# A change to a kernel

A Trainium2 kernel in Tile. Each change is traced through the code before it is run; then its result is given, and at the end why.

## The inputs

From the reference program:

~~~python
D_MODEL = 1024
BATCH = 1
SEQ = 256
DEPTH = 2
GRID_W = 64
CTX_LEN = 256
EPS = 1e-6
MLSTM_HEADS = 8
MLSTM_DQK = 64
MLSTM_DV = 64
MLSTM_CONV = 3
MLSTM_CHUNK = 64
DIFF_HEADS = 4
DIFF_DQK = 64
DIFF_DV = 128
ROPE_BASE = 10000.0
Q_BLOCK = 128
CONV_WIDTH = 31
D_FF = 2816
N_EXPERTS = 8
TOP_K = 2
D_FF_EXPERT = 2816
MOE_BLOCK = 128
MQK = MLSTM_HEADS * MLSTM_DQK
MV = MLSTM_HEADS * MLSTM_DV
MG = 4 * MLSTM_HEADS
DQK = DIFF_HEADS * 2 * DIFF_DQK
DVW = DIFF_HEADS * DIFF_DV
OFF_MQ = 0
OFF_MK = OFF_MQ + MQK
OFF_MV = OFF_MK + MQK
OFF_MO = OFF_MV + MV
OFF_MG = OFF_MO + MV
OFF_DQ = OFF_MG + MG
OFF_DK = OFF_DQ + DQK
OFF_DV = OFF_DK + DQK
IN0_WIDTH = OFF_DV + DVW
MIX0_WIDTH = MV + DVW
kernel_name = 'hybrid_mlstm_diffattn_conformer_moe_dit'
F32 = jnp.float32
~~~

The reference program's inputs, by name, type and shape:

~~~text
x: float32 [1, 256, 1024]
c: float32 [1, 1024]
ctx: float32 [1, 256, 1024]
c_ctx: float32 [1024]
l0_mod_w: float32 [1024, 6144]
l0_mod_b: float32 [6144]
l0_mix_pre_g: float32 [1024]
l0_mix_post_g: float32 [1024]
l0_w_in: float32 [1024, 3616]
l0_mlstm_gate_b: float32 [32]
l0_mlstm_conv_w: float32 [3, 1024]
l0_mlstm_norm_g: float32 [512]
l0_lambda_q1: float32 [64]
l0_lambda_k1: float32 [64]
l0_lambda_q2: float32 [64]
l0_lambda_k2: float32 [64]
l0_diff_norm_g: float32 [512]
l0_w_out: float32 [1024, 1024]
l0_ffn_pre_g: float32 [1024]
l0_ffn_post_g: float32 [1024]
l0_ffn_w1: float32 [1024, 2816]
l0_ffn_w3: float32 [1024, 2816]
l0_ffn_w2: float32 [2816, 1024]
l1_mod_w: float32 [1024, 6144]
l1_mod_b: float32 [6144]
l1_mix_pre_g: float32 [1024]
l1_mix_post_g: float32 [1024]
l1_conv_pw1_w: float32 [1024, 2048]
l1_conv_pw1_b: float32 [2048]
l1_conv_dw_w: float32 [31, 1024]
l1_conv_dw_b: float32 [1024]
l1_conv_ln_g: float32 [1024]
l1_conv_ln_b: float32 [1024]
l1_conv_pw2_w: float32 [1024, 1024]
l1_conv_pw2_b: float32 [1024]
l1_ffn_pre_g: float32 [1024]
l1_ffn_post_g: float32 [1024]
l1_router_w: float32 [1024, 8]
l1_moe_w1: float32 [8, 1024, 2816]
l1_moe_w3: float32 [8, 1024, 2816]
l1_moe_w2: float32 [8, 2816, 1024]
~~~

## The kernel

This version passes the check below. Parts that the changes do not touch are left out, as marked.

~~~python
import math
from contextlib import ExitStack
import numpy as np
import concourse.bass as bass
import concourse.tile as tile
from concourse import mybir
from concourse._compat import with_exitstack
F32 = mybir.dt.float32
F32R = mybir.dt.float32r
I32 = mybir.dt.int32
U32 = mybir.dt.uint32
AF = mybir.ActivationFunctionType
ALU = mybir.AluOpType
AX = mybir.AxisListType
P = 128
D = 1024
KT = D // P
T = 256
TT = T // P
S = 512
DFF = 2816
NE = 8
EPS = 1e-6
NEG = -1.0e30
LAM_INIT = 0.8 - 0.6 * math.exp(-0.3 * 0)
UW = 2048
HW = T + 32
NV = 2
# ... lines 29 to 45 left out
CST, CST_W = _const_layout()
CST_A = CST["cos"][0]
CST_B = CST["mask"][0]
def _constants():
    c = np.zeros((P, CST_W), np.float32)
    def put(n, a):
        o, w = CST[n]
        c[: a.shape[0], o : o + w] = a
# ... lines 54 to 59 left out
    inv = (f32(10000.0) ** (-np.arange(0, 32, 2, dtype=f32) / f32(32))).astype(f32)
# ... lines 61 to 87 left out
COL, COL_W = _col_layout()
def _columns(i):
    c = np.zeros((P, COL_W), np.float32)
    def put(n, a):
        o, w = COL[n]
        c[: a.shape[0], o : o + w] = a
    def v(a):
        a = np.asarray(a).reshape(-1)
        return a.reshape(-1, P).T
# ... lines 97 to 122 left out
    def add(key, a):
        idx[key] = len(us)
        us.append(np.asarray(a).reshape(P, -1))
    def wst(w, c0):
        return w[:, c0 : c0 + 256].reshape(KT, P, 2, P).transpose(1, 2, 0, 3)
    def wst8(w, c0):
        return w[:, c0 : c0 + 256].reshape(KT, P, 256).transpose(1, 0, 2)
    def tst(w, k0, c0, n=512):
        nk = UW // n
        return w[k0 * P : (k0 + nk) * P, c0 : c0 + n].reshape(nk, P, n).transpose(1, 0, 2)
# ... lines 133 to 183 left out
def build(ctx: ExitStack, tc: tile.TileContext, d, unit, dbg=None):
    nc = tc.nc
    dbg = dbg or (lambda *a: None)
    sb = ctx.enter_context(tc.tile_pool(name="sb", bufs=1))
    ps = ctx.enter_context(tc.tile_pool(name="ps", bufs=4, space=bass.MemoryType.PSUM))
    ctr = [0]
    def nm(s):
        ctr[0] += 1
        return f"{s}_{ctr[0]}"
# ... lines 193 to 195 left out
    RING = {"raw": 4, "whi": 4, "wlo": 4}
    pos_ = {"raw": 0, "whi": 0, "wlo": 0}
    def tl(shape, tag, dt=F32, bufs=1):
        pool = sb
        for n, tags in (("l0", L0), ("l1", L1)):
            if tag in tags:
                pool, bufs = pools[n], tags[tag]
        return pool.tile(shape, dt, tag=tag, name=nm(tag), bufs=RING.get(tag, bufs))
    HW_ = UW // 2
    def ring(tag, dt=F32, w=UW):
        n2 = L1[tag + "2"] if "l1" in pools else 0
        q = pos_[tag] % (RING[tag] + n2)
        pos_[tag] += 1
        return tl([P, w], tag if q < RING[tag] else tag + "2", dt)
    def open_pool(n):
        pools[n] = tc.tile_pool(name=n, bufs=1)
        guard = pools[n]
        pools[n] = guard.__enter__()
        return guard
    def pm(tag="mm"):
        return ps.tile([P, 512], F32, tag=tag, name=nm(tag))
    V, A, G, PE = nc.vector, nc.scalar, nc.gpsimd, nc.tensor
    def mm(out, lhsT, rhs, start, stop):
        PE.matmul(out, lhsT, rhs, start=start, stop=stop)
    def f(ap):
        return ap.bitcast(F32)
    guard = open_pool("l0")
    xt = tl([P, TT, D], "x")
# ... lines 224 to 233 left out
    def late_loads():
        nc.sync.dma_start(cst2, d["cst"][:, CST_A:CST_B])
        nc.sync.dma_start(mask0, d["cst"][:, CST_B:])
    def K(n, a=0, b=None):
        o, w = CST[n]
        src, o = (cst, o) if o < CST_A else (cst2, o - CST_A)
        return src[:, o + a : o + (w if b is None else b)]
    def C(n, a=0, b=None):
        o, w = COL[n]
        return col[:, o + a : o + (w if b is None else b)]
    ident = K("ident")
# ... lines 245 to 249 left out
    room = []
    def raw(key, src=None):
        src = d["w"][unit[key]] if src is None else src
        tag = room.pop(0) if room else "raw"
        if tag == "xn":
            t = [tl([P, HW_], tag, bufs=2) for _ in range(2)]
            for q in range(2):
                nc.sync.dma_start(t[q], src[:, HW_ * q : HW_ * q + HW_])
            return t
        t = ring("raw") if tag == "raw" else tl([P, UW], tag)
        nc.sync.dma_start(t, src)
        return t[:, :HW_], t[:, HW_:]
    pre = {}
    def split(key, tag=None):
        if key in pre:
            return pre.pop(key)
        return halves(raw(key), tag)
    def ready(*keys):
        for k in keys:
            pre[k] = split(k)
    def half(r, q, room=None):
        cq = slice(HW_ * q, HW_ * q + HW_)
        rq = r[q]
        if room is None:
            hi = ring("whi", F32R, HW_)
            lo = ring("wlo", F32R, HW_)
        else:
            hi, lo = (t[:, cq] for t in room)
        A.copy(hi, rq)
        V.tensor_tensor(lo, rq, f(hi), ALU.subtract)
        return hi, lo
    def halves(r, tag=None):
        room = None if tag is None else [tl([P, UW], tag, F32R) for _ in range(2)]
        return [half(r, q, room) for q in range(2)]
    class Ahead:
        def __init__(self, keys):
            self.todo = [(k, q) for k in keys for q in range(2)]
            self.have = {}
        def step(self, n=1):
            for k, q in self.todo[:n]:
                if (k, q) in self.have:
                    continue
                if q == 0:
                    self.r = raw(k)
                self.have[k, q] = half(self.r, q)
            del self.todo[:n]
        def get(self, k, q):
            while (k, q) not in self.have:
                self.step()
            return self.have.pop((k, q))
    def by_k(half, n):
        return [t.rearrange("p (k c) -> p k c", k=n) for t in half]
    def hilo(src, hi, lo):
        A.copy(hi, src)
        V.tensor_tensor(lo, src, f(hi), ALU.subtract)
# ... lines 305 to 307 left out
    def modulation_input():
        A.activation(sct, C("c", 0, 16), AF.Tanh, scale=0.5)
        V.tensor_scalar(sct, sct, 1.0, 0.5, ALU.add, ALU.mult)
        V.tensor_tensor(sc, sct, C("c", 0, 16), ALU.mult)
        V.tensor_copy(scb[:, :, 0:16], sc[:, 0:8].unsqueeze(2).to_broadcast([P, KT, 16]))
        V.tensor_copy(scb[:, :, 16:32], sc[:, 8:16].unsqueeze(2).to_broadcast([P, KT, 16]))
    modc = [tl([P, 48], "modc0"), tl([P, 48], "modc1")]
    ugain = tl([P, 2, KT], "ugain")
    ushift = tl([P, 2, KT], "ushift")
    def mod_finish(l, g, pr, bank="aux"):
        rt = tl([P, 512], "cv", bufs=2)
        A.copy(rt, pr)
        pt = pm(bank)
        for b in range(4):
            PE.transpose(pt[:, P * b : P * b + P], rt[:, P * b : P * b + P], ident)
        v = pt.rearrange("p (b c i) -> p b c i", b=4, c=4)
        w = slice(16 * g, 16 * g + 16)
        mb = C("modb%d" % l)[:, w].rearrange("p (c b) -> p b c", b=4)
        V.tensor_tensor(modc[l][:, w].rearrange("p (c b) -> p b c", b=4), v[:, :, :, 0], mb, ALU.add)
    def mod_first(k, r):
        pr = pm("aux")
        for q in range(2):
            for c in range(4):
                kk = 2 * c + q
                mm(pr[32 * c : 32 * c + 32, :T], scb[:, kk, :], r[c // 2][:, T * (kk % 4) : T * (kk % 4) + T], q == 0, q == 1)
        rt = tl([P, T], "v32", bufs=2)
        A.copy(rt, pr[:, :T])
        return k, rt
    def mod_second(k, rt):
        pt = pm("aux")
        for s in range(2):
            mm(pt[:, 2 * s : 2 * s + 2], rt[:, P * s : P * s + P], K("msel"), True, True)
        b = C("modb0")
        V.tensor_scalar(ushift[:, :, k], pt[:, 0:2], b[:, k : k + 1], None, ALU.add)
        V.tensor_scalar(ugain[:, :, k], pt[:, 2:4], b[:, 8 + k : 9 + k], 1.0, ALU.add, ALU.add)
        V.tensor_scalar(ugain[:, :, k], ugain[:, :, k], C("g00", k, k + 1), None, ALU.mult)
    def mod_steps(l, g):
        pr = pm("mm")
        for k in range(KT):
            r = raw(("mod", l, g, k))
            for c in range(4):
                mm(pr[32 * c : 32 * c + 32, :], scb[:, k, :], r[c // 2][:, 512 * (c % 2) : 512 * (c % 2) + 512], k == 0, k == KT - 1)
            if k < KT - 1:
                yield
        mod_finish(l, g, pr)
        yield
    def mod_steps_v(l, g):
        acc = [tl([P, UW // 2], "xn", bufs=2) for _ in range(2)]
# ... lines 356 to 371 left out
    def fill(n=1000):
        while background and n > 0:
            if next(background[0], 0) == 0:
                background.pop(0)
            else:
                n -= 1
    def gain(g, scale):
        t = tl([P, 8], nm("gain"))
        V.scalar_tensor_tensor(t, scale, 1.0, g, ALU.add, ALU.mult)
        return t
    def rowb(colv, tag="gp"):
        t = tl([P, D], tag)
        for h in range(2):
            p_ = pm("aux")
            for k in range(4):
                PE.transpose(p_[:, P * k : P * k + P], colv[:, 4 * h + k : 4 * h + k + 1].to_broadcast([P, P]), ident)
            A.copy(t[:, 512 * h : 512 * h + 512], p_)
        return t
    def split_k(t):
        return [t[:, k, :] for k in range(t.shape[1])]
    def rstd_tok(ss, n, width):
        m = tl([P, n], nm("ms"))
        V.tensor_scalar(m, ss, 1.0 / width, EPS, ALU.mult, ALU.add)
        r = tl([P, n], nm("rs"))
        G.tensor_tensor(r, m, mhalf[:, :n], ALU.pow)
        return r
    def normed(src, t):
        ss = tl([P, 3], nm("ss"))
        for c in range(2):
            jk = tl([P, 512], "cvt", mybir.dt.bfloat16, bufs=2)
            A.activation(jk, src[:, t, 512 * c : 512 * c + 512], AF.Square, accum_out=ss[:, c : c + 1])
        V.tensor_tensor(ss[:, 2:3], ss[:, 0:1], ss[:, 1:2], ALU.add)
        r = rstd_tok(ss[:, 2:3], 1, D)
        xs = tl([P, D], "xn", bufs=2)
        for c in range(2):
            cs = slice(512 * c, 512 * c + 512)
            V.tensor_scalar(xs[:, cs], src[:, t, cs], r, None, ALU.mult)
        return xs
    def turn(xs, evac):
        for kp in range(KT // 2):
            pt = pm("aux")
            for j in range(2):
                for t in range(TT):
                    kk = P * (2 * kp + j)
                    PE.transpose(pt[:, T * j + P * t : T * j + P * t + P], xs[t][:, kk : kk + P], ident)
            evac(kp, pt)
    def turn_norm(src, evac):
        turn([normed(src, t) for t in range(TT)], evac)
    def affine(kp, src, gcol, scol, hi2, lo2, keep=None):
        v = tl([P, 2, T], "cv", bufs=2) if keep is None else keep[:, 2 * kp : 2 * kp + 2, :]
        for j in range(2):
            k = 2 * kp + j
            A.activation(v[:, j], src[:, j], AF.Identity, bias=scol[:, k : k + 1], scale=gcol[:, k : k + 1])
        V.tensor_copy(hi2, v)
        V.tensor_tensor(lo2, v, f(hi2), ALU.subtract)
    def prenorm(src, gcol, scol, hi, lo, keep=None):
        def evac(kp, pt):
            k2 = slice(2 * kp, 2 * kp + 2)
            affine(kp, pt.rearrange("p (j t) -> p j t", j=2), gcol, scol, hi[:, k2], lo[:, k2], keep)
        turn_norm(src, evac)
    def postnorm(ys, gp):
        for t in range(TT):
            ss = tl([P, 3], nm("ss"))
            w = tl([P, D], "xn", bufs=2)
            for c in range(2):
                cs = slice(512 * c, 512 * c + 512)
                jk = tl([P, 512], "cvt", mybir.dt.bfloat16, bufs=2)
                A.activation(jk, ys[t][c], AF.Square, accum_out=ss[:, c : c + 1])
                V.tensor_tensor(w[:, cs], ys[t][c], gp[:, cs], ALU.mult)
            V.tensor_tensor(ss[:, 2:3], ss[:, 0:1], ss[:, 1:2], ALU.add)
            r = rstd_tok(ss[:, 2:3], 1, D)
            for c in range(2):
                cs = slice(512 * c, 512 * c + 512)
                V.scalar_tensor_tensor(xt[:, t, cs], w[:, cs], r, xt[:, t, cs], ALU.mult, ALU.add)
    def rms_part(src, o):
        jk = tl([P, 512], "cvt", mybir.dt.bfloat16, bufs=2)
        A.activation(jk, src, AF.Square, scale=D**-0.5, accum_out=o)
    def rms_inv(ss):
        m = tl([P, 1], nm("ms"))
        V.tensor_scalar(m, ss[:, 0:1], ss[:, 1:2], EPS, ALU.add, ALU.add)
        r = tl([P, 1], nm("rs"))
        G.tensor_tensor(r, m, mhalf[:, :1], ALU.pow)
        return r
    class Norms:
        def __init__(self, ys, gp):
            self.ys, self.gp = ys, gp
            self.w = [tl([P, D], "xn", bufs=2) for _ in range(TT)]
            self.sy, self.sx = ([tl([P, 2], nm("ss")) for _ in range(TT)] for _ in range(2))
        def part(self, src, o):
            jk = tl([P, 512], "cvt", mybir.dt.bfloat16, bufs=2)
            A.activation(jk, src, AF.Square, scale=D**-0.5, accum_out=o)
        def inv(self, ss):
            m = tl([P, 1], nm("ms"))
            V.tensor_scalar(m, ss[:, 0:1], ss[:, 1:2], EPS, ALU.add, ALU.add)
            r = tl([P, 1], nm("rs"))
            G.tensor_tensor(r, m, mhalf[:, :1], ALU.pow)
            return r
        def y(self, t, c):
            self.part(self.ys[t][c], self.sy[t][:, c : c + 1])
            cs = slice(512 * c, 512 * c + 512)
            V.tensor_tensor(self.w[t][:, cs], self.ys[t][c], self.gp[:, cs], ALU.mult)
        def x(self, t):
            r = self.inv(self.sy[t])
            for c in range(2):
                cs = slice(512 * c, 512 * c + 512)
                V.scalar_tensor_tensor(xt[:, t, cs], self.w[t][:, cs], r, xt[:, t, cs], ALU.mult, ALU.add)
                self.part(xt[:, t, cs], self.sx[t][:, c : c + 1])
        def over(self, t, r):
            xs = tl([P, D], "xn", bufs=2)
            V.tensor_scalar(xs[:, :512], xt[:, t, :512], r, None, ALU.mult)
            A.mul(xs[:, 512:], xt[:, t, 512:], r)
            return xs
    def turned(src):
        out = []
        for b in range(2):
            pt = pm("aux")
            for k in range(4):
                kk = P * (4 * b + k)
                PE.transpose(pt[:, P * k : P * k + P], src[:, kk : kk + P], ident)
            out.append(pt.rearrange("p (k t) -> p k t", k=4))
        return out
    def fence_after(*ins):
        fence = ExitStack()
        for i in ins:
            fence.enter_context(tc.issue_after(i.ins))
        return fence
    def boundary(ys, gp, evac, lo_part):
        N = Norms(ys, gp)
        N.y(0, 0)
        N.y(0, 1)
        N.x(0)
        r = N.inv(N.sx[0])
        N.y(1, 0)
        xs0 = N.over(0, r)
        N.y(1, 1)
        b0 = turned(xs0)
        e0 = evac(0, 0, b0[0])
        N.x(1)
        r = N.inv(N.sx[1])
        lo_part(0, 0, e0)
        e1 = evac(0, 1, b0[1])
        b1 = turned(N.over(1, r))
        e0 = evac(1, 0, b1[0])
        lo_part(1, 0, e0)
        e2 = evac(1, 1, b1[1])
        lo_part(0, 1, e1)
        return fence_after(*lo_part(1, 1, e2))
    def modulate(gcol, scol, hi, lo):
        def evac(t, b, pt):
            v = tl([P, 4, P], "cv", bufs=2)
            for j in range(4):
                k = 4 * b + j
                i = A.activation(v[:, j], pt[:, j], AF.Identity, bias=scol[:, k : k + 1], scale=gcol[:, k : k + 1])
            return v, i
        def lo_part(t, b, v):
            for h in range(2):
                o = (slice(None), slice(4 * b + 2 * h, 4 * b + 2 * h + 2), slice(P * t, P * t + P))
                vh = v[0][:, 2 * h : 2 * h + 2]
                V.tensor_copy(hi[o], vh)
                i = V.tensor_tensor(lo[o], vh, f(hi)[o], ALU.subtract)
            return v[1], i
        return evac, lo_part
    ET = mybir.EngineType
    def in_order(*engines):
        return tc.manual_schedule(engines=set(engines or (ET.PE, ET.DVE, ET.Activation)))
    xT = [tl([P, KT, T], "W8") for _ in range(2)]
    def keep_x(z):
        return lambda kp, pt: V.tensor_copy(xT[z][:, 2 * kp : 2 * kp + 2, :], pt.rearrange("p (j t) -> p j t", j=2))
    uh2 = [tl([P, 4, S], "U8", F32R) for _ in range(2)]
    ul2 = [tl([P, 4, S], t, F32R) for t in ("U8", "W8")]
    uh = [uh2[k // 4][:, k % 4, :] for k in range(KT)]
    ul = [ul2[k // 4][:, k % 4, :] for k in range(KT)]
    def modulated(z, kp):
        k2, tz = slice(2 * kp % 4, 2 * kp % 4 + 2), slice(T * z, T * z + T)
        affine(kp, xT[z][:, 2 * kp : 2 * kp + 2, :], ugain[:, z], ushift[:, z], uh2[kp // 2][:, k2, tz], ul2[kp // 2][:, k2, tz])
    vc_ = tl([P, 24, 66], "W8")
# ... lines 548 to 553 left out
    def tstat_half(pv, half, kk0, ts):
        h, l = by_k(half, 2)
        for t in ts:
            ts_ = slice(P * t, P * t + P)
            for k in range(2):
                kk = kk0 + k
                mm(pv[t], uh[kk][:, ts_], h[:, k], kk == 0, False)
                mm(pv[t], uh[kk][:, ts_], l[:, k], False, False)
                mm(pv[t], ul[kk][:, ts_], h[:, k], False, kk == KT - 1)
# ... lines 563 to 579 left out
    W = halves(rv)
# ... lines 581 to 622 left out
    def wstat(half, out, n0, n1):
        h, l = by_k(half, KT)
        for k in range(KT):
            mm(out, h[:, k], uh[k][:, n0:n1], k == 0, False)
            mm(out, h[:, k], ul[k][:, n0:n1], False, False)
            mm(out, l[:, k], uh[k][:, n0:n1], False, k == KT - 1)
    qq = tl([P, 2, 4, T], "W8")
    qT, dqT = qq[:, 0], qq[:, 1]
    for j2 in range(2):
        W = split(("q", j2))
# ... lines 633 to 664 left out
    IG = tl([8, 2, S], "pT", bufs=2)
    LF = tl([8, 2, S], "pT", bufs=2)
# ... lines 667 to 672 left out
    A.activation(r8a, r8a, AF.Exp, scale=-1.0)
    A.activation(r8a, r8a, AF.Ln, bias=onec[:8])
    V.scalar_tensor_tensor(LF, LF, 0.0, r8a, ALU.min, ALU.subtract)
    def rev(ap):
        return bass.AP(tensor=ap.tensor, offset=ap.offset + ap.shape[1] - 1, ap=[list(ap.ap[0]), [-1, ap.shape[1]]])
    BC = r8b
# ... lines 679 to 685 left out
    CS = r8a
# ... lines 687 to 696 left out
    MR = tl([8, 2, T], "cv", bufs=2)
    for dr in range(2):
        src, dst = CS[:, dr, 0:T], MR[:, dr, :]
# ... lines 700 to 702 left out
    EM = tl([8, 2, T], "cv", bufs=2)
    V.tensor_tensor(EM, BC[:, :, 0:T], MR, ALU.add)
    A.activation(EM, EM, AF.Exp, scale=-1.0)
# ... lines 706 to 709 left out
    WI = tl([8, 2, T], "cvt", bufs=2)
# ... lines 711 to 731 left out
    for j2 in range(2):
        W = split(("k", j2))
# ... lines 734 to 748 left out
    def tstat4(key, evac):
        pv = [pm("mm") for _ in range(4)]
        for j in range(2):
            W = split((key, j))
            fill(1)
            for q in range(2):
                tstat_half(pv, W[q], 4 * j + 2 * q, range(4))
        for t in range(4):
            evac(t, pv[t])
# ... lines 758 to 776 left out
    def rope(src, dst):
        a = tl([P, T], "cvt", bufs=2)
        b = tl([P, T], "cvt", bufs=2)
        V.tensor_tensor(a, src, K("cos"), ALU.mult)
        V.stream_shuffle(b, src, [(i + 16) % 32 for i in range(32)])
        V.tensor_tensor(b, b, K("sin"), ALU.mult)
        V.tensor_tensor(dst, a, b, ALU.add)
    for j2 in range(2):
        W = split(("dq", j2))
# ... lines 786 to 794 left out
    for j2 in range(2):
        W = split(("dk", j2))
# ... lines 797 to 808 left out
    for j2 in range(2):
        W = split(("o", j2))
# ... lines 811 to 821 left out
    BLK = ([(0, 0), (0, 1), (1, 0)], [(0, 1), (1, 0), (1, 1)])
# ... lines 823 to 825 left out
    def state_query(i):
        pw = pm("aux")
        sel = selp[:, P * i : P * i + P]
        mm(pw, sel, WIh, True, False)
        mm(pw, sel, WIl, False, True)
        V.tensor_tensor(qw[:, i], pw.rearrange("p (r t) -> p r t", r=2), qT[:, i, :].unsqueeze(1).to_broadcast([P, 2, T]), ALU.mult)
# ... lines 832 to 887 left out
    def head_norm_t(src, r):
        c = src.shape[2]
        w = tl([P, TT, P], "v32", bufs=2)
        V.tensor_tensor(w.rearrange("p t (c e) -> p t c e", c=c), src, r.unsqueeze(3).to_broadcast([P, TT, c, P // c]), ALU.mult)
        pt = pm("aux")
        for t in range(TT):
            PE.transpose(pt[:, P * t : P * t + P], w[:, t, :], ident)
        return pt[:, :T]
    def pair_rstd(i):
        m = tl([P, TT, 2], nm("pm"))
        V.tensor_scalar(m, ssm[:, :, 2 * i : 2 * i + 2], 1.0 / 64, EPS, ALU.mult, ALU.add)
        r = tl([P, TT, 2], nm("pr"))
        G.tensor_tensor(r, m, mhalf[:, 0:4].rearrange("p (t c) -> p t c", t=TT), ALU.pow)
        return r
    def pair_out(i, r):
        pt = head_norm_t(hm[:, :, 2 * i : 2 * i + 2, :], r)
        v = tl([P, T], "v32", bufs=2)
        V.tensor_tensor(v, pt, sgo[:, i, :], ALU.mult)
        hilo(v, mh[:, i, :], ml[:, i, :])
# ... lines 907 to 937 left out
    def diff_b(h, t):
        e = ess.pop((h, t))
        if t == 0:
            pTs[h] = tl([P, 4, T], "pT", bufs=2)
        pt = pm("aux")
        for kt in range(4):
            PE.transpose(pt[:, P * kt : P * kt + P], e[:, P * kt : P * kt + P], ident)
        A.copy(pTs[h][:, :, P * t : P * t + P], pt.rearrange("p (k t) -> p k t", k=4))
# ... lines 946 to 959 left out
    def diff_out(h):
        pt = head_norm_t(*dif.pop(h))
        g = dng8[:, h : h + 1]
        A.mul(mh[:, 4 + h, :], pt, g)
        V.scalar_tensor_tensor(ml[:, 4 + h, :], pt, g, f(mh)[:, 4 + h, :], ALU.mult, ALU.subtract)
# ... lines 965 to 998 left out
    def tstat2(keys, hT, lT, tag, then, extra=None):
        ys = [[None, None], [None, None]]
        for c in range(2):
            for t in range(TT):
                ys[t][c] = pm("aux")
        def part(c, t, kk, h, l):
            ts_ = slice(P * t, P * t + P)
            mm(ys[t][c], hT[:, kk, ts_], h, kk == 0 and extra is None, False)
            mm(ys[t][c], hT[:, kk, ts_], l, False, False)
            mm(ys[t][c], lT[:, kk, ts_], h, False, kk == KT - 1)
# ... lines 1009 to 1013 left out
        for j in range(2):
            W = [split(keys + (0, j)), split(keys + (1, j), tag)]
# ... lines 1016 to 1030 left out
    def gprow(m, a, pcol):
        t = tl([P, 8], nm("gpc"))
        V.tensor_tensor(t, m[:, a : a + 8], pcol, ALU.mult)
        return rowb(t)
    gp = gprow(m0, 16, C("p00"))
    ys = tstat2(("wout",), mh, ml, "W8", [("f1", 0), ("f3", 0)])
# ... lines 1037 to 1046 left out
    gp = gprow(m0, 40, C("p01"))
    ys = [[pm("aux") for _ in range(2)] for _ in range(TT)]
    def ffn_a(jj):
        pp = []
        for n in ("f1", "f3"):
            W = split((n, jj))
# ... lines 1053 to 1062 left out
    def ffn_b(jj, k, t, c, hhl, W):
        hh, hl = hhl[:, 0], hhl[:, 1]
        h, l = W[k]
        ts_, cs = slice(P * t, P * t + P), slice(512 * c, 512 * c + 512)
        a, z = jj == 0 and k == 0, jj == 10 and k == 1
        mm(ys[t][c], hh[:, k, ts_], h[:, cs], a, False)
        mm(ys[t][c], hh[:, k, ts_], l[:, cs], False, False)
        mm(ys[t][c], hl[:, k, ts_], h[:, cs], False, z)
    prev = None
    for jj in range(11):
# ... lines 1073 to 1076 left out
        if prev is not None and jj < 10:
            W = split(("f2", jj - 1))
# ... lines 1079 to 1092 left out
    m1 = modc[1]
# ... lines 1094 to 1107 left out
    def conv_shift(k):
        hd = hdram.tile([P, HW], F32, tag="hd", name=nm("hd"), bufs=4)
        nc.sync.dma_start(hd, hp[k])
        x4 = x4s[k % 3]
        for j in range(4):
            nc.sync.dma_start(x4[32 * j : 32 * j + 32], hd[:, j : j + HW - 4].rearrange("(c p) t -> p c t", c=4))
    def conv(k):
        w4 = w4s[k // 2][k % 2].rearrange("p (b c) -> p b c", c=32)
        x4 = x4s[k % 3]
        pk = pm("mm")
        for q in range(8):
            for c in range(4):
                mm(pk[32 * c : 32 * c + 32, :T], w4[:, 8 * c + q, :], x4[:, c, 4 * q : 4 * q + T], q == 0, q == 7)
        convolved(k, pk[:, :T], C("dwb", k, k + 1))
    def conv_v(k):
        o, w = cvo[:, k, :], C("dwv", 31 * k, 31 * k + 31)
        V.tensor_scalar(o, hp[k][:, 0:T], w[:, 0:1], C("dwb", k, k + 1), ALU.mult, ALU.add)
        for j in range(1, 31):
            yield
            V.scalar_tensor_tensor(o, hp[k][:, j : j + T], w[:, j : j + 1], o, ALU.mult, ALU.add)
        convolved(k, o, None)
        yield
    on = tl([P, P], "on")
# ... lines 1131 to 1134 left out
    def sums(n, k):
        q = tl([P, T], "v32", bufs=2)
        A.activation(q, cvo[:, k, :], AF.Square)
        for g, src in ((n % 2, cvo[:, k, :]), (2 + n % 2, q)):
            mm(psum_[32 * g : 32 * g + 32, :T], one[:, :32], src, n < 2, n >= KT - 2)
# ... lines 1140 to 1162 left out
    def drain(n=0):
        while len(pend) > n:
            sums(*pend.pop(0))
    hdram = ctx.enter_context(tc.tile_pool(name="hdram", bufs=1, space=bass.MemoryType.DRAM))
    def glu(jj, pp):
        for j in range(2):
            k = 2 * jj + j
            s = tl([P, 512], "cv", bufs=2)[:, :T]
            A.activation(s, pp[1][:, T * j : T * j + T], AF.Tanh, bias=b2[:, 8 + k : 9 + k], scale=0.5)
            A.activation(s, s, AF.Copy, bias=0.5, scale=0.5)
            V.scalar_tensor_tensor(hp[k][:, 15 : 15 + T], pp[0][:, T * j : T * j + T], C("pw1b", k, k + 1), s, ALU.add, ALU.mult)
            if k < NV:
                background.append(conv_v(k))
# ... lines 1176 to 1221 left out
    gp = gprow(m1, 16, C("p10"))
# ... lines 1223 to 1236 left out
    for q in (1, 0):
        for t in range(TT):
            j = TT * q + t
            PE.transpose(prs[:, P * j : P * j + P], rc[:, q, t : t + 1].to_broadcast([P, P]), ident)
    order.__exit__(None, None, None)
    sh = tl([P, KT, T], "B8", F32R, bufs=6)
    sl = tl([P, KT, T], "B8", F32R, bufs=6)
    for k in range(KT):
        v = tl([P, T], "v32", bufs=2)
        V.tensor_tensor(v, cvo[:, k, :], prs[:, T : 2 * T], ALU.mult)
        V.tensor_tensor(v, v, prs[:, 0:T], ALU.subtract)
        A.activation(v, v, AF.Silu, bias=C("lnb", k, k + 1), scale=C("lng", k, k + 1))
        hilo(v, sh[:, k, :], sl[:, k, :])
    def addb(acc, c):
        for k in range(4):
            j = 4 * c + k
            mm(acc[:, P * k : P * k + P], C("pw2b", j, j + 1).to_broadcast([P, P]), ident, k == 0, False)
    gmoe, smoe = gain(C("g11"), m1[:, 32:40]), m1[:, 24:32]
    rw = tl([P, KT, NE], "rwg")
    V.tensor_tensor(rw, C("rw").rearrange("p (k e) -> p k e", k=KT), gmoe.unsqueeze(2).to_broadcast([P, KT, NE]), ALU.mult)
    pl = pm("mm")
    for k in range(KT):
        mm(pl[:, :NE], smoe[:, k : k + 1].to_broadcast([P, P]), C("rw", NE * k, NE * k + NE), k == 0, k == KT - 1)
    lb = tl([P, NE], "lb")
    V.tensor_copy(lb, pl[:, :NE])
    with in_order(ET.PE):
        ys = tstat2(("pw2",), sh, sl, "B8", [("m1", 0, 0, 0), ("m3", 0, 0, 0), ("m1", 0, 0, 1)], extra=addb)
    room += ["raw"] * 6 + ["B8"] * 3 + ["xn"] + (["raw"] * 6 + ["B8"] * 2) * 33
    xT_ = tl([P, KT, T], "B8")
    tkh = tl([P, TT, D], "B8", F32R)
    tkl = tl([P, TT, D], "B8", F32R)
    lg = tl([P, TT, NE], "lg")
    s0 = tl([P, TT, NE], "s0")
    sel = tl([P, TT, NE], "sel")
    gt = tl([P, TT, NE], "gt")
    pos = tl([P, TT, NE], "pos")
    mx8 = tl([P, TT, 8], "mx8")
    ix8 = tl([P, TT, 8], "ix8", U32)
# ... lines 1275 to 1277 left out
    def copied(t, banks, engs):
        for b in range(2):
            engs[b](xT_[:, 4 * b : 4 * b + 4, P * t : P * t + P], banks[b])
    def logits(t):
        for k in range(KT):
            mm(plg[t][:, :NE], xT_[:, k, P * t : P * t + P], rw[:, k], k == 0, k == KT - 1)
    def top2(t, r):
        l, m, i = lg[:, t], mx8[:, t], ix8[:, t]
        V.scalar_tensor_tensor(l, plg[t][:, :NE], r, lb, ALU.mult, ALU.add)
        V.max(m, l)
        V.max_index(i, m, l)
        V.tensor_copy(ixf[:, t], i[:, 0:2])
        V.tensor_scalar(s0[:, t], K("iota8"), ixf[:, t, 0:1], None, ALU.is_equal)
        V.scalar_tensor_tensor(sel[:, t], K("iota8"), ixf[:, t, 1:2], s0[:, t], ALU.is_equal, ALU.add)
    def parts(t, c, xs):
        cs = slice(512 * c, 512 * c + 512)
        hilo(xs[:, cs], tkh[:, t, cs], tkl[:, t, cs])
    def slots(t):
        pp = pm("mm")
        mm(pp[:, :NE], K("tri"), sel[:, t], True, t == 0)
        if t:
            mm(pp[:, :NE], one, sel[:, 0], False, True)
        V.tensor_copy(pos[:, t], pp[:, :NE])
    def onehot(dst, iota_eq, selc):
        V.tensor_scalar(dst, K("iota"), iota_eq, selc, ALU.is_equal, ALU.mult)
    def gather(Os, hdst, ldst, w_, hi_copy=A.copy, kps=range(KT // 2)):
        for kp in kps:
            p_ = pm("aux")
            for j in range(2):
                ks = P * (2 * kp + j)
                for t in range(TT):
                    for n, src in enumerate((tkh, tkl)):
                        mm(p_[:, w_ * j : w_ * j + w_], src[:, t, ks : ks + P], Os[t], t + n == 0, t + n == 2)
            v = tl([P, 2, T], "cvt", bufs=2)[:, :, :w_]
            for j in range(2):
                k = 2 * kp + j
                i = A.activation(v[:, j], p_[:, w_ * j : w_ * j + w_], AF.Identity, bias=smoe[:, k : k + 1], scale=gmoe[:, k : k + 1])
            h = hdst[:, 2 * kp : 2 * kp + 2, :w_]
            hi_copy(h, v)
            i2 = V.tensor_tensor(ldst[:, 2 * kp : 2 * kp + 2, :w_], v, f(h), ALU.subtract)
        return i, i2
    def pair_onehot(e, O, t):
        for e2 in range(2):
            onehot(O[:, t, e2, :], pos[:, t, e + e2 : e + e2 + 1], sel[:, t, e + e2 : e + e2 + 1])
    def pair_gather(O, hi_copy=A.copy, kps=range(4)):
        return gather([O[:, t] for t in range(TT)], gTh, gTl, T, hi_copy, kps)
    with in_order():
        N = Norms(ys, gp)
# ... lines 1326 to 1328 left out
        N.x(0)
        r0 = N.inv(N.sx[0])
        b0 = turned(xt[:, 0])
        copied(0, b0, (A.copy, V.tensor_copy))
        logits(0)
        N.y(1, 1)
        xs0 = N.over(0, r0)
        N.x(1)
        r1 = N.inv(N.sx[1])
        b1 = turned(xt[:, 1])
        top2(0, r0)
        copied(1, b1, (V.tensor_copy, A.copy))
        logits(1)
        parts(0, 0, xs0)
        parts(0, 1, xs0)
        slots(0)
        O = O0 = tl([P, TT, 2, P], "oh", F32R)
        pair_onehot(0, O, 0)
        xs1 = N.over(1, r1)
        parts(1, 0, xs1)
        top2(1, r1)
        slots(1)
        pair_onehot(0, O, 1)
        parts(1, 1, xs1)
        gTh = tl([P, KT, T], "B8", F32R)
        gTl = tl([P, KT, T], "B8", F32R)
        i2 = pair_gather(O, V.tensor_copy, range(2))
    fence = fence_after(*i2)
    dbg("x2", xt)
    acc = None
    class Expert:
        def __init__(self, load, gTh, gTl, ss_, OTe, gcol, first):
            self.load, self.gTh, self.gTl, self.ss_ = load, gTh, gTl, ss_
            self.OTe, self.gcol, self.first = OTe, gcol, first
            self.s, self.hhl, self.yp = {}, {}, None
        def up(self, j, mid={}):
            w_ = 512 if j < 5 else 256
            pp = [pm("mm") for _ in range(2)]
            for h in range(2 if j < 5 else 1):
                for n in range(2):
                    W = self.load(("m1", "m3")[n], j, h)
                    if (h, n) in mid:
                        mid[h, n]()
                    nk = UW // w_
                    o = pp[n][:, :w_]
                    for k in range(nk):
                        kk = nk * h + k
                        hv, lv_ = by_k(W[k // (nk // 2)], nk // 2)
                        q = k % (nk // 2)
                        mm(o, self.gTh[:, kk, self.ss_], hv[:, q], kk == 0, False)
                        mm(o, self.gTh[:, kk, self.ss_], lv_[:, q], False, False)
                        mm(o, self.gTl[:, kk, self.ss_], hv[:, q], False, kk == KT - 1)
            s = tl([P, 512], "cv", bufs=2)
            A.activation(s[:, :w_], pp[0][:, :w_], AF.Silu)
            V.tensor_tensor(s[:, :w_], s[:, :w_], pp[1][:, :w_], ALU.mult)
            self.s[j] = s
        def turn(self, j):
            nf = 4 if j < 5 else 2
            s = self.s.pop(j)
            pt = pm("aux")
            for q in range(nf):
                PE.transpose(pt[:, P * q : P * q + P], s[:, P * q : P * q + P], ident)
            hhl = tl([P, 2, 4, P], "pT", F32R, bufs=2)
            hilo(pt[:, : nf * P].rearrange("p (k s) -> p k s", k=nf), hhl[:, 0, :nf], hhl[:, 1, :nf])
            self.hhl[j] = hhl
        def down(self, j):
            if self.yp is None:
                self.yp = [pm("aux") for _ in range(2)]
            hhl = self.hhl.pop(j)
            hh, hl = hhl[:, 0], hhl[:, 1]
            for h in range(2 if j < 5 else 1):
                W = self.load("m2", j, h)
                for k in range(2):
                    hv, lv_ = W[k]
                    q = 2 * h + k
                    for c in range(2):
                        cs = slice(512 * c, 512 * c + 512)
                        a, z = j == 0 and q == 0, j == 5 and q == 1
                        mm(self.yp[c], hh[:, q, :], hv[:, cs], a, False)
                        mm(self.yp[c], hh[:, q, :], lv_[:, cs], False, False)
                        mm(self.yp[c], hl[:, q, :], hv[:, cs], False, z)
        def combine(self):
            nonlocal acc
            if acc is None:
                acc = tl([P, TT, D], "B8")
            yh = tl([P, D], "xn", F32R, bufs=2)
            yl = tl([P, D], "xn", F32R, bufs=2)
            for c in range(2):
                cs = slice(512 * c, 512 * c + 512)
                hilo(self.yp[c], yh[:, cs], yl[:, cs])
            for t in range(TT):
                for c in range(2):
                    cs = slice(512 * c, 512 * c + 512)
                    p_ = pm("aux")
                    mm(p_, self.OTe[:, P * t : P * t + P], yh[:, cs], True, False)
                    mm(p_, self.OTe[:, P * t : P * t + P], yl[:, cs], False, True)
                    if self.first:
                        V.tensor_scalar(acc[:, t, cs], p_, self.gcol(t), None, ALU.mult)
                    else:
                        V.scalar_tensor_tensor(acc[:, t, cs], p_, self.gcol(t), acc[:, t, cs], ALU.mult, ALU.add)
    def gates():
        V.tensor_tensor(gg[:, :, 1], mx8[:, :, 1], mx8[:, :, 0], ALU.subtract)
        A.activation(gg[:, :, 1], gg[:, :, 1], AF.Exp)
        V.tensor_scalar(gg[:, :, 0], gg[:, :, 1], 1.0, None, ALU.add)
        V.reciprocal(gg[:, :, 0], gg[:, :, 0])
        V.tensor_tensor(gg[:, :, 1], gg[:, :, 1], gg[:, :, 0], ALU.mult)
        s1 = tl([P, TT, NE], "s1")
        V.tensor_tensor(s1, sel, s0, ALU.subtract)
        for t in range(TT):
            V.tensor_scalar(gt[:, t, :], s0[:, t, :], gg[:, t, 0:1], None, ALU.mult)
            V.scalar_tensor_tensor(gt[:, t, :], s1[:, t, :], gg[:, t, 1:2], gt[:, t, :], ALU.mult, ALU.add)
        pcnt = pm("mm")
        for t in range(TT):
            mm(pcnt[:, 0:8], one, sel[:, t, :], t == 0, t == TT - 1)
        cmax = tl([P, 1], "cmax")
        V.tensor_reduce(cmax, pcnt[:, 0:8], AX.X, ALU.max)
        cmi = tl([P, 1], "cmi", I32)
        V.tensor_copy(cmi, cmax)
        return cmi
    dbg("gt", gt)
    dbg("pos", pos)
    dbg("sel", sel)
    def pair(e):
        if e:
            O = tl([P, TT, 2, P], "oh", F32R)
            for t in range(TT):
                pair_onehot(e, O, t)
        else:
            O = O0
        OT = tl([P, 2, T], "oht", F32R)
        def turn_sel():
            pt = pm("aux")
            for e2 in range(2):
                for t in range(TT):
                    q = T * e2 + P * t
                    PE.transpose(pt[:, q : q + P], f(O)[:, t, e2, :], ident)
            A.copy(OT, pt.rearrange("p (e t) -> p e t", e=2))
        late[:] = [turn_sel, lambda: pair_gather(O)]
        return [
            Expert(
                lambda n, j, h, e=e + e2: split((n, e, j, h)),
                gTh, gTl, slice(P * e2, P * e2 + P), OT[:, e2, :],
                lambda t, e=e + e2: gt[:, t, e : e + 1], e + e2 == 0,
            )
            for e2 in range(2)
        ]
    late = []
    ex = pair(0)
    steps = [(e, j) for e in range(NE) for j in range(6)]
    for i, (e, j) in enumerate(steps):
        if i:
            e0, j0 = steps[i - 1]
            mid = {((1, 0) if j < 5 else (0, 1)): lambda: ex[e0].turn(j0)}
        else:
            mid = {(0, 1): lambda: pair_gather(O0, V.tensor_copy, range(2, 4))}
        ex[e].up(j, mid)
        if i == 0:
            late[0]()
            fence.close()
            cmi = gates()
            gp = gprow(m1, 40, C("p11"))
        if e % 2 == 1 and e + 1 < NE:
            if j == 3:
                ex += pair(e + 1)
                late[0]()
            if j == 5:
                late[1]()
        if i:
            ex[e0].down(j0)
            if j0 == 5:
                ex[e0].combine()
    ex[-1].turn(5)
    ex[-1].down(5)
    ex[-1].combine()
    over = nc.values_load(cmi[0:1, 0:1], min_val=0, max_val=T)
    with tc.If(over > P):
        with tc.For_i(0, NE, 1) as e:
            colv = tl([P, 3, TT], "ovc")
            for n, src in enumerate((pos, sel, gt)):
                V.tensor_copy(colv[:, n, :], src[:, :, bass.ds(e, 1)].rearrange("p t o -> p (t o)"))
            V.tensor_scalar(colv[:, 0, :], colv[:, 0, :], float(-P), None, ALU.add)
            O2 = tl([P, TT, P], "cv", F32R, bufs=2)
            OT2 = tl([P, T], "cvt", F32R, bufs=2)
            pt = pm("aux")
            for t in range(TT):
                onehot(O2[:, t, :], colv[:, 0, t : t + 1], colv[:, 1, t : t + 1])
                PE.transpose(pt[:, P * t : P * t + P], f(O2)[:, t, :], ident)
            A.copy(OT2, pt[:, :T])
            g2h = tl([P, KT, P], "B8", F32R, bufs=4)
            g2l = tl([P, KT, P], "B8", F32R, bufs=4)
            gather([O2[:, t, :] for t in range(TT)], g2h, g2l, P)
            nu = unit[("m1", 1, 0, 0)] - unit[("m1", 0, 0, 0)]
            def load(n, j, h):
                u = unit[(n, 0, j, h)]
                return halves(raw(None, d["w"][bass.ds(e * nu + u, 1)].rearrange("o p c -> p (o c)")))
            x2 = Expert(load, g2h, g2l, slice(0, P), OT2, lambda t: colv[:, 2, t : t + 1], False)
            for j in range(6):
                x2.up(j)
                x2.turn(j)
                x2.down(j)
            x2.combine()
    dbg("acc", acc)
    postnorm([[acc[:, t, 512 * c : 512 * c + 512] for c in range(2)] for t in range(TT)], gp)
    nc.sync.dma_start(d["out"].rearrange("(t p) d -> p t d", p=P), xt)
    guard.__exit__(None, None, None)
def arrays_of(inputs):
    inputs = {k: np.asarray(v) for k, v in inputs.items()}
    us, idx = _weights(inputs)
    w = np.empty((len(us), P, UW), np.float32)
    for n, u in enumerate(us):
        w[n] = u
    wg = inputs["l0_w_in"][:, 2048:2080].reshape(KT, P, 32).transpose(1, 0, 2)
    return {
        "x": np.ascontiguousarray(inputs["x"].reshape(T, D)),
        "ctx": np.ascontiguousarray(inputs["ctx"].reshape(T, D)),
        "cols": _columns(inputs),
        "cst": _constants(),
        "wg": np.ascontiguousarray(wg),
        "w": w,
    }, idx
def kernel(**inputs):
    import concourse.bacc as bacc
    from concourse.bass_utils import run_bass_kernel_spmd
    arrays, idx = arrays_of(inputs)
    nc = bacc.Bacc("TRN2", target_bir_lowering=False, num_devices=1)
    d = {k: nc.dram_tensor(k, a.shape, mybir.dt.from_np(a.dtype), kind="ExternalInput").ap() for k, a in arrays.items()}
    d["out"] = nc.dram_tensor("out", (T, D), F32, kind="ExternalOutput").ap()
    with tile.TileContext(nc) as tc:
        build(tc, d, idx)
    r = run_bass_kernel_spmd(nc, [arrays], core_ids=[0])
    return r.results[0]["out"].reshape(1, T, D)
~~~

## The check

Each version is built for the chip and then run in the instruction-level simulator with its race detector on. The run must end, and the outputs must be finite and agree with the reference within bounds. A version can fail by a data race, a semaphore race, a deadlock, NaN or inf, wrong values, a read of memory that it has not written, or a refusal by the build. The simulator fills memory that was never written with NaN and refuses most reads of bytes that still belong to an earlier tile. Tile gives a tile its slot at its first write; tiles of one tag take their slots in the order in which the code first writes them, while other ready work may be reordered; a deadlock over slots is found when the kernel is built. The race detector takes semaphore waits and drains, with what follows from them, as order. Queue order serves between TensorE's matmuls and transposes, except in the row-tile case below; on another engine it does not order a compute instruction's write after an earlier compute instruction's read, whatever the distance. It also counts as data races, when nothing orders them, two engines on one PSUM bank and 32-partition quadrant, reads included; two matmuls from different row tiles of one tiling mode into one bank and quadrant; and two Pool instructions in which different Q7 cores both read or both write the same 16 partitions, the cores being counted from each operand's start partition. A wait on an engine's compute instruction covers its earlier compute instructions. Most reads of SBUF or PSUM bytes last written under another tensor's name are refused, padding included.

## Change 1, to the kernel above

~~~diff
--- before.py
+++ after.py
@@ -453,9 +453,9 @@
         G.tensor_tensor(r, m, mhalf[:, :1], ALU.pow)
         return r
     class Norms:
-        def __init__(self, ys, gp):
+        def __init__(self, ys, gp, tag="xn"):
             self.ys, self.gp = ys, gp
-            self.w = [tl([P, D], "xn", bufs=2) for _ in range(TT)]
+            self.w = [tl([P, D], tag, bufs=2) for _ in range(TT)]
             self.sy, self.sx = ([tl([P, 2], nm("ss")) for _ in range(TT)] for _ in range(2))
         def part(self, src, o):
             jk = tl([P, 512], "cvt", mybir.dt.bfloat16, bufs=2)
@@ -473,9 +473,11 @@
         def x(self, t):
             r = self.inv(self.sy[t])
             for c in range(2):
-                cs = slice(512 * c, 512 * c + 512)
-                V.scalar_tensor_tensor(xt[:, t, cs], self.w[t][:, cs], r, xt[:, t, cs], ALU.mult, ALU.add)
-                self.part(xt[:, t, cs], self.sx[t][:, c : c + 1])
+                self.add(t, c, r)
+                self.part(xt[:, t, 512 * c : 512 * c + 512], self.sx[t][:, c : c + 1])
+        def add(self, t, c, r):
+            cs = slice(512 * c, 512 * c + 512)
+            V.scalar_tensor_tensor(xt[:, t, cs], self.w[t][:, cs], r, xt[:, t, cs], ALU.mult, ALU.add)
         def over(self, t, r):
             xs = tl([P, D], "xn", bufs=2)
             V.tensor_scalar(xs[:, :512], xt[:, t, :512], r, None, ALU.mult)
@@ -1300,9 +1302,9 @@
         V.tensor_copy(pos[:, t], pp[:, :NE])
     def onehot(dst, iota_eq, selc):
         V.tensor_scalar(dst, K("iota"), iota_eq, selc, ALU.is_equal, ALU.mult)
-    def gather(Os, hdst, ldst, w_, hi_copy=A.copy, kps=range(KT // 2)):
+    def gather(Os, hdst, ldst, w_, hi_copy=A.copy, kps=range(KT // 2), bank="aux"):
         for kp in kps:
-            p_ = pm("aux")
+            p_ = pm(bank)
             for j in range(2):
                 ks = P * (2 * kp + j)
                 for t in range(TT):
@@ -1357,9 +1359,9 @@
     dbg("x2", xt)
     acc = None
     class Expert:
-        def __init__(self, load, gTh, gTl, ss_, OTe, gcol, first):
+        def __init__(self, load, gTh, gTl, ss_, OTe, gcol, first=False, bank="aux"):
             self.load, self.gTh, self.gTl, self.ss_ = load, gTh, gTl, ss_
-            self.OTe, self.gcol, self.first = OTe, gcol, first
+            self.OTe, self.gcol, self.first, self.bank = OTe, gcol, first, bank
             self.s, self.hhl, self.yp = {}, {}, None
         def up(self, j, mid={}):
             w_ = 512 if j < 5 else 256
@@ -1385,7 +1387,7 @@
         def turn(self, j):
             nf = 4 if j < 5 else 2
             s = self.s.pop(j)
-            pt = pm("aux")
+            pt = pm(self.bank)
             for q in range(nf):
                 PE.transpose(pt[:, P * q : P * q + P], s[:, P * q : P * q + P], ident)
             hhl = tl([P, 2, 4, P], "pT", F32R, bufs=2)
@@ -1407,25 +1409,29 @@
                         mm(self.yp[c], hh[:, q, :], hv[:, cs], a, False)
                         mm(self.yp[c], hh[:, q, :], lv_[:, cs], False, False)
                         mm(self.yp[c], hl[:, q, :], hv[:, cs], False, z)
+        def parts(self):
+            yh, yl = (tl([P, D], "xn", F32R, bufs=2) for _ in range(2))
+            for c in range(2):
+                cs = slice(512 * c, 512 * c + 512)
+                hilo(self.yp[c], yh[:, cs], yl[:, cs])
+            return yh, yl
+        def back(self, ys, t, c):
+            cs = slice(512 * c, 512 * c + 512)
+            p_ = pm(self.bank)
+            for n, y in enumerate(ys):
+                mm(p_, self.OTe[:, P * t : P * t + P], y[:, cs], n == 0, n == 1)
+            if self.first:
+                V.tensor_scalar(acc[:, t, cs], p_, self.gcol(t), None, ALU.mult)
+            else:
+                V.scalar_tensor_tensor(acc[:, t, cs], p_, self.gcol(t), acc[:, t, cs], ALU.mult, ALU.add)
         def combine(self):
             nonlocal acc
             if acc is None:
                 acc = tl([P, TT, D], "B8")
-            yh = tl([P, D], "xn", F32R, bufs=2)
-            yl = tl([P, D], "xn", F32R, bufs=2)
-            for c in range(2):
-                cs = slice(512 * c, 512 * c + 512)
-                hilo(self.yp[c], yh[:, cs], yl[:, cs])
+            ys = self.parts()
             for t in range(TT):
                 for c in range(2):
-                    cs = slice(512 * c, 512 * c + 512)
-                    p_ = pm("aux")
-                    mm(p_, self.OTe[:, P * t : P * t + P], yh[:, cs], True, False)
-                    mm(p_, self.OTe[:, P * t : P * t + P], yl[:, cs], False, True)
-                    if self.first:
-                        V.tensor_scalar(acc[:, t, cs], p_, self.gcol(t), None, ALU.mult)
-                    else:
-                        V.scalar_tensor_tensor(acc[:, t, cs], p_, self.gcol(t), acc[:, t, cs], ALU.mult, ALU.add)
+                    self.back(ys, t, c)
     def gates():
         V.tensor_tensor(gg[:, :, 1], mx8[:, :, 1], mx8[:, :, 0], ALU.subtract)
         A.activation(gg[:, :, 1], gg[:, :, 1], AF.Exp)
@@ -1472,6 +1478,34 @@
             )
             for e2 in range(2)
         ]
+    def overflow():
+        over = nc.values_load(cmi[0:1, 0:1], min_val=0, max_val=T)
+        with tc.If(over > P):
+            with tc.For_i(0, NE, 1) as e:
+                colv = tl([P, 3, TT], "ovc")
+                for n, src in enumerate((pos, sel, gt)):
+                    V.tensor_copy(colv[:, n, :], src[:, :, bass.ds(e, 1)].rearrange("p t o -> p (t o)"))
+                V.tensor_scalar(colv[:, 0, :], colv[:, 0, :], float(-P), None, ALU.add)
+                O2 = tl([P, TT, P], "cv", F32R, bufs=2)
+                OT2 = tl([P, T], "cvt", F32R, bufs=2)
+                pt = pm("mm")
+                for t in range(TT):
+                    onehot(O2[:, t, :], colv[:, 0, t : t + 1], colv[:, 1, t : t + 1])
+                    PE.transpose(pt[:, P * t : P * t + P], f(O2)[:, t, :], ident)
+                A.copy(OT2, pt[:, :T])
+                g2h = tl([P, KT, P], "B8", F32R, bufs=4)
+                g2l = tl([P, KT, P], "B8", F32R, bufs=4)
+                gather([O2[:, t, :] for t in range(TT)], g2h, g2l, P, bank="mm")
+                nu = unit[("m1", 1, 0, 0)] - unit[("m1", 0, 0, 0)]
+                def load(n, j, h):
+                    u = unit[(n, 0, j, h)]
+                    return halves(raw(None, d["w"][bass.ds(e * nu + u, 1)].rearrange("o p c -> p (o c)")))
+                x2 = Expert(load, g2h, g2l, slice(0, P), OT2, lambda t: colv[:, 2, t : t + 1], bank="mm")
+                for j in range(6):
+                    x2.up(j)
+                    x2.turn(j)
+                    x2.down(j)
+                x2.combine()
     late = []
     ex = pair(0)
     steps = [(e, j) for e in range(NE) for j in range(6)]
@@ -1499,37 +1533,25 @@
                 ex[e0].combine()
     ex[-1].turn(5)
     ex[-1].down(5)
-    ex[-1].combine()
-    over = nc.values_load(cmi[0:1, 0:1], min_val=0, max_val=T)
-    with tc.If(over > P):
-        with tc.For_i(0, NE, 1) as e:
-            colv = tl([P, 3, TT], "ovc")
-            for n, src in enumerate((pos, sel, gt)):
-                V.tensor_copy(colv[:, n, :], src[:, :, bass.ds(e, 1)].rearrange("p t o -> p (t o)"))
-            V.tensor_scalar(colv[:, 0, :], colv[:, 0, :], float(-P), None, ALU.add)
-            O2 = tl([P, TT, P], "cv", F32R, bufs=2)
-            OT2 = tl([P, T], "cvt", F32R, bufs=2)
-            pt = pm("aux")
-            for t in range(TT):
-                onehot(O2[:, t, :], colv[:, 0, t : t + 1], colv[:, 1, t : t + 1])
-                PE.transpose(pt[:, P * t : P * t + P], f(O2)[:, t, :], ident)
-            A.copy(OT2, pt[:, :T])
-            g2h = tl([P, KT, P], "B8", F32R, bufs=4)
-            g2l = tl([P, KT, P], "B8", F32R, bufs=4)
-            gather([O2[:, t, :] for t in range(TT)], g2h, g2l, P)
-            nu = unit[("m1", 1, 0, 0)] - unit[("m1", 0, 0, 0)]
-            def load(n, j, h):
-                u = unit[(n, 0, j, h)]
-                return halves(raw(None, d["w"][bass.ds(e * nu + u, 1)].rearrange("o p c -> p (o c)")))
-            x2 = Expert(load, g2h, g2l, slice(0, P), OT2, lambda t: colv[:, 2, t : t + 1], False)
-            for j in range(6):
-                x2.up(j)
-                x2.turn(j)
-                x2.down(j)
-            x2.combine()
-    dbg("acc", acc)
-    postnorm([[acc[:, t, 512 * c : 512 * c + 512] for c in range(2)] for t in range(TT)], gp)
-    nc.sync.dma_start(d["out"].rearrange("(t p) d -> p t d", p=P), xt)
+    overflow()
+    od = d["out"].rearrange("(t p) d -> p t d", p=P)
+    with in_order():
+        N = Norms([[acc[:, t, 512 * c : 512 * c + 512] for c in range(2)] for t in range(TT)], gp, "whi")
+        ys = ex[-1].parts()
+        for t in range(TT):
+            for c in range(2):
+                ex[-1].back(ys, t, c)
+        r = []
+        for t in range(TT):
+            N.y(t, 0)
+            N.y(t, 1)
+            r.append(N.inv(N.sy[t]))
+        for t in range(TT):
+            for c in range(2):
+                N.add(t, c, r[t])
+                if t or c:
+                    cs = slice(512 * c * t, 512 * c + 512)
+                    nc.sync.dma_start(od[:, t, cs], xt[:, t, cs])
     guard.__exit__(None, None, None)
 def arrays_of(inputs):
     inputs = {k: np.asarray(v) for k, v in inputs.items()}
~~~

### Trace

1. The diff, hunk by hunk.
 - `Norms.__init__` gains `tag="xn"`, which picks the pool tag of `self.w` (two [P,1024] F32 tiles, 4 KiB each).
 - `Norms.x` has its update moved to `add(t, c, r)`, on `xt`, `w` and `r`.
 - `gather` gains `bank="aux"`, which picks the PSUM tag of `p_`.
 - `Expert` gains `first=False, bank="aux"`. `turn` takes its bank from `self.bank`.
 - `combine` is split into `parts` (two "xn" tiles) and `back` (one bank, `acc`).
 - The overflow block becomes `overflow()`, with "mm" for its transposes, gather, turn and back.
 - At the tail, `overflow()` runs before the last expert's combination. The last combination and the post norm run under `in_order()`, `w` uses tag "whi", and the output goes out in three DMAs.

2. `Norms.x` and `add`. For t=0, c=0 and then c=1, `x` calls `self.add(t, c, r)` and then `self.part(xt[:, t, 512*c : 512*c+512], ...)`. These are the same instructions in the same order as before. The default tag keeps "xn" for the earlier users, so nothing changes there.

3. `Expert` arguments. `pair` passes seven positional values, the last being `e + e2 == 0`, so `first` is set for expert 0 only and `bank` is "aux". The overflow expert passes six positionals and `bank="mm"`, so `first` is False, as before. In `back`, n=0 gives start True and stop False, and n=1 gives start False and stop True. That is the same pair of matmuls over `yh` and `yl`.

4. Who creates `acc`? `back` reads it as a free variable of `build`, and `combine` declares it `nonlocal`. Expert 0's `combine` runs at step (1,0) and allocates it, and its `back` calls overwrite all four (t, c) blocks with `tensor_scalar`. Expert 7 calls only `parts` and `back`, after that. Closed by `acc = tl([P, TT, D], "B8")` in `combine`.

5. PSUM during the overflow. The pool has 4 slots per tag, so "mm" and "aux" together fill 8 banks. `ex[-1].yp` is two "aux" banks, first written at `ex[7].down(0)` and now held until after the loop. Can the loop body still get its banks?
 - Inside the body `pt = pm("mm")`, `gather(..., bank="mm")`, `turn` with `self.bank` = "mm", `up` with two "mm" tiles, and `back` with "mm".
 - The only "aux" request is in `down`: `self.yp = [pm("aux") for _ in range(2)]`. It is made once, since `For_i` traces the body once.
 - So "aux" holds 2 + 2 = 4. Expert 6's `back` tiles were read by VectorE at step (7,0). Expert 7's `turn(5)` tile is read by `hilo` before `down(5)`. Neither needs an instruction after the loop for its release.
 - For "mm", `up` holds two until `s` is formed, and `turn` holds one until `hilo`. The gather's four tiles are each released by their activations. No "mm" tile stays live from outside, as `pcnt` was read in `gates`.
 It fits exactly, and no cycle arises.

6. Could the loop disturb the partial sum in `ex[-1].yp`? The group closed at j=5, q=1 (`z` True). The Trainium skill's PSUM page says a first matmul clears written bits over its own 2 KiB bank only and leaves data alone. The loop's groups lie in other banks, since the tile is live until `parts`. The data survives, whether or not the `If` is taken.

7. SBUF tiles live over the loop. After `ex[-1].down(5)` expert 7 needs `OTe` (tag "oht") and `yp`. The loop writes "ovc", "cv", "cvt", "B8", "pT", "xn" and the weight rings, and never "oht". In the old order `yh` and `yl` were done before the loop; now they are first written after it. Inside, `x2.parts` takes the two "xn" slots and `x2.back` reads them in the same body. The outer pair then finds them free. `tkh` and `tkl`, which the overflow gather reads, are kept as before; `gTh` and `gTl` were last read in `up(5)`.

8. Weight loads. `room` holds 10 + 8*33 = 274 entries. The main loop takes 264 − 3 = 261, leaving 13 for the overflow's 33 loads, and the rest go to `ring("raw")`. The last combination makes no `raw` call, so moving it changes no index in this sequence.

9. The "whi" tag for `w`. `RING` gives it 4 slots, and `half` makes [P,1024] F32R tiles there, 4 KiB, the size of `w`. The two `w` tiles are first written in `N.y`, after the loop. All earlier "whi" tiles were read by matmuls that ended in `down`. `N.y(t,0)` and `N.y(t,1)` fill both halves of `w[t]` before `N.add` reads either, so there is no stale or NaN read. Nothing later asks for "whi", and the dtype mix is harmless because `w` feeds no matmul.

10. Does the `in_order` tail close a cycle? Each engine's written order is as follows.
 - ScalarE: two copies in `parts`, then four Squares.
 - VectorE: two subtracts, four `acc` updates, then for t=0 two products and the `m` sum, the same for t=1, then four adds.
 - TensorE: eight matmuls.
 - GpSimd: two `pow` operations.
 Each wait points back: matmul on `yh`/`yl`, update on matmul, Square on update, `m` on both Squares, add on `pow`. The `back` tiles need "aux" slots; x2's two and, after `parts`, the outer two are free. `jk` rotates through "cvt", and each is only written. No forward wait is found.

11. Numerics. `part` scales by `D**-0.5` before squaring, so the two sums already give the mean. `inv` adds them and EPS and raises to the power in `mhalf`. The old `postnorm` divided by D afterwards; the value is the same up to rounding. Adding the overflow before expert 7 reorders a sum of fp32 terms only.

12. Tiles never written. `Norms` makes two `sx` tiles that this use neither writes nor reads. With no write they get no slot, and nothing reads them. Removed `ss` [P,3] tiles are replaced by `sy` [P,2], so growth is tiny.

13. Output slices. (t,c) = (0,0) issues none. (0,1) gives `slice(0, 1024)`, after both adds for t=0. (1,0) gives `slice(0, 512)`. (1,1) gives `slice(512, 1024)`. Every element of `out` is written once. The sync DMA reads `xt` after the VectorE writes, by Tile's tracked dependency, and the t=1 adds touch other columns.

14. Names. `cmi` is bound at step i=0, before `overflow()` is called. `e` and `load` are now local to `overflow`, and `e * nu + u` uses the loop variable. `od[:, t, cs]` and `xt[:, t, cs]` both have 128 partitions. GpSimd touches only SBUF tiles `m`, `mhalf` and `r`, on equal partitions, so no core conflict appears.

15. Weighing. No step ended in a fault. The riskiest new access is the read of `ex[-1].yp` after a loop that also asks for "aux" banks. The line that closes it is `x2 = Expert(..., bank="mm")`, with the gather's `bank="mm"`: only `x2.yp` competes, and 2 + 2 banks fit in 4. A remaining doubt is the manual order right after a control-flow block, which the printed lines do not contradict. The forecast is that the version passes.

Verdict before the run: it passes the check (chance of passing: 86 in 100).

### Result

The version passed the check.

## Why change 1 passed

A near version deadlocked:

~~~text
DeadlockException: Deadlock detected!
Tile aux_2740_13000 (needed by I-12980, BassTileConditionalBlock from kernel.py::1477) is waiting for a slot of tag 'aux' of pool 'ps' (bufs=4); only 2 of that tag's slots are held (by aux_2592_12352, aux_2593_12353), but this control-flow block can't start until as many are free as its body uses.
If the tiles on a line above must be live at the same time, raise bufs= for their tag or give some of them another tag.
  line 1560, in kernel: with tile.TileContext(nc) as tc:
~~~

From that version to this one (the hunks that bear on the fault; 3 others are left out):

~~~diff
--- before.py
+++ after.py
@@ -1301,7 +1303,7 @@
     def onehot(dst, iota_eq, selc):
         V.tensor_scalar(dst, K("iota"), iota_eq, selc, ALU.is_equal, ALU.mult)
-    def gather(Os, hdst, ldst, w_, hi_copy=A.copy, kps=range(KT // 2)):
+    def gather(Os, hdst, ldst, w_, hi_copy=A.copy, kps=range(KT // 2), bank="aux"):
         for kp in kps:
-            p_ = pm("aux")
+            p_ = pm(bank)
             for j in range(2):
                 ks = P * (2 * kp + j)
@@ -1483,5 +1489,5 @@
                 O2 = tl([P, TT, P], "cv", F32R, bufs=2)
                 OT2 = tl([P, T], "cvt", F32R, bufs=2)
-                pt = pm("aux")
+                pt = pm("mm")
                 for t in range(TT):
                     onehot(O2[:, t, :], colv[:, 0, t : t + 1], colv[:, 1, t : t + 1])
@@ -1490,5 +1496,5 @@
                 g2h = tl([P, KT, P], "B8", F32R, bufs=4)
                 g2l = tl([P, KT, P], "B8", F32R, bufs=4)
-                gather([O2[:, t, :] for t in range(TT)], g2h, g2l, P)
+                gather([O2[:, t, :] for t in range(TT)], g2h, g2l, P, bank="mm")
                 nu = unit[("m1", 1, 0, 0)] - unit[("m1", 0, 0, 0)]
                 def load(n, j, h):
@@ -1527,12 +1533,24 @@
                 ex[e0].combine()
     ex[-1].turn(5)
-    last = raw(("m2", NE - 1, 5, 0))
+    ex[-1].down(5)
     overflow()
-    ex[-1].load = lambda *k: halves(last)
-    ex[-1].down(5)
-    ex[-1].combine()
-    dbg("acc", acc)
-    postnorm([[acc[:, t, 512 * c : 512 * c + 512] for c in range(2)] for t in range(TT)], gp)
-    nc.sync.dma_start(d["out"].rearrange("(t p) d -> p t d", p=P), xt)
+    od = d["out"].rearrange("(t p) d -> p t d", p=P)
+    with in_order():
+        N = Norms([[acc[:, t, 512 * c : 512 * c + 512] for c in range(2)] for t in range(TT)], gp, "whi")
+        ys = ex[-1].parts()
+        for t in range(TT):
+            for c in range(2):
+                ex[-1].back(ys, t, c)
+        r = []
+        for t in range(TT):
+            N.y(t, 0)
+            N.y(t, 1)
+            r.append(N.inv(N.sy[t]))
+        for t in range(TT):
+            for c in range(2):
+                N.add(t, c, r[t])
+                if t or c:
+                    cs = slice(512 * c * t, 512 * c + 512)
+                    nc.sync.dma_start(od[:, t, cs], xt[:, t, cs])
     guard.__exit__(None, None, None)
 def arrays_of(inputs):
~~~

The tightest point is the `aux` tag, with four slots. `ex[-1].yp` takes two at its first write in `ex[-1].down(0)` and is read only by `ex[-1].parts()`, after `overflow()`. The loop body must therefore live on the other two.

The body's only `aux` request is `self.yp = [pm("aux") for _ in range(2)]` in `x2.down`. Its transposes, gather, `turn` and `back` take "mm", through `pt = pm("mm")`, `bank="mm"` in the gather call and `bank="mm"` for `x2`. So 2 + 2 fill four slots.

The near version also kept two `aux` tiles over the block: its message counts two slots held, by `aux_2592_12352` and `aux_2593_12353`. These are likely the last expert's `yp`, since its `down(5)` came after `overflow()`. There the body asked `pm("aux")` for its transposes, and `gather` had a fixed `p_ = pm("aux")` as well, so the body used more than the two left.

The deciding rule is the message's: a control-flow block cannot start until as many slots are free as its body uses. The kernel before the change met it because `ex[-1].combine()` read `yp` before the block. The build stopped the near version, so nothing reached a chip.

The trace in hindsight. The forecast was right. Step 5 decided it: it counted two `aux` tiles held across the block plus two for `x2.yp` against four slots, and named `bank="mm"` as what keeps the rest out. No step's conclusion is false, but step 5's reason that `yp` is "made once" is incomplete: the traced body calls `x2.down` six times, and the guard `if self.yp is None` is what keeps it to one request. The result settles step 15's doubt about "the manual order right after a control-flow block" for this build. Step 7's "two "xn" slots" and step 9's placement of "whi" rest partly on the left-out lists `L0` and `L1`. Step 8's subtraction of three loads rests on left-out lines of `tstat2`; its 274, 261 and 13 recount. Whether the check's inputs take the overflow branch is not shown.

To carry over. When tiles that the body of a Tile control-flow block does not use are kept live across the block, add the slots of each tag they hold to the slots the block's body uses, and compare the sum with that tag's bufs.
